# A change to a kernel

A Trainium2 kernel in Tile. Each change is traced through the code before it is run; then its result is given, and at the end why.

## The inputs

From the reference program:

~~~python
D_MODEL = 1024
BATCH = 1
SEQ = 512
DEPTH = 2
N_MIXERS = 2
HEAD_DIM = 64
ATTN_HEADS = D_MODEL // HEAD_DIM
ATTN_WIDTH = ATTN_HEADS * HEAD_DIM
DILATED_GROUPS = ((128, 1), (512, 4), (2048, 16))
N_GROUPS_A = len(DILATED_GROUPS)
ATTN_IN_COLS = 3 * N_GROUPS_A * ATTN_WIDTH + ATTN_WIDTH
REL_BUCKETS = 32
REL_MAX_DIST = 2048
SSM_WIDTH = D_MODEL
SSM_GROUP = 16
SSM_N_GROUPS = SSM_WIDTH // SSM_GROUP
SSM_STATE = 64
N_ATTN_LAYERS = (DEPTH + 1) // 2
N_SSM_LAYERS = DEPTH // 2
EPS = 1e-6
NEG = -1e30
DEPTH_2 = 4
N_MIXERS_2 = 3
N_A = (DEPTH_2 + 2) // N_MIXERS_2
N_B = (DEPTH_2 + 1) // N_MIXERS_2
N_C = DEPTH_2 // N_MIXERS_2
DA_HEADS = 8
DA_HEAD_DIM = 64
DA_QK = 2 * DA_HEADS * DA_HEAD_DIM
DA_V = DA_HEADS * 2 * DA_HEAD_DIM
HG_EXPAND = 128
HG_HEADS = D_MODEL // HG_EXPAND
HG_KDIM = HG_EXPAND
HG_VDIM = D_MODEL // HG_HEADS
HG_FDIM = HG_HEADS * HG_KDIM
HG_CHUNK = 64
SW_Q_HEADS = 16
SW_KV_HEADS = 2
SW_HEAD_DIM = 64
SW_GROUP = SW_Q_HEADS // SW_KV_HEADS
def setup_inputs(seed=0):
    out = dict(first_inputs(seed))
    for name, value in second_inputs(seed + 1).items():
        if name != "x":
            out[name + "_2"] = value
    return out
def setup_inputs(seed=0):
    import zlib
    import numpy as np
    out = dict(_drawn_inputs(seed))
    spreads = {}
    factors = {'ssm_a_re': 8.0,
     'ssm_b_glu': 8.0,
     'hg_lower_bound_2': 8.0,
     'da_subln_2': 8.0,
     'hg_gnorm_2': 8.0,
     'sw_sinks_2': 8.0}
    for name, (base, spread) in spreads.items():
        noise = np.random.default_rng([zlib.crc32(name.encode()), seed]).standard_normal(out[name].shape)
        drawn = base * np.exp(spread * noise) if base else spread * noise
        out[name] = jnp.asarray(drawn.astype(out[name].dtype))
    for name, factor in factors.items():
        out[name] = (out[name] * factor).astype(out[name].dtype)
    return out
~~~

## The kernel

This version passes the check below. Parts that the changes do not touch are left out, as marked.

~~~python
import math
from contextlib import ExitStack
import numpy as np
import concourse.bass as bass
import concourse.tile as tile
from concourse import mybir
from concourse._compat import with_exitstack
F32 = mybir.dt.float32
F32R = mybir.dt.float32r
ACTF = mybir.ActivationFunctionType
ALU = mybir.AluOpType
AX = mybir.AxisListType
P = 128
S = 512
D = 1024
TB = S // P
KT = D // P
ALPHA = 8.0 ** 0.25
BIG = 1e30
class Core:
    def __init__(self, ctx, tc):
        self.tc = tc
        nc = self.nc = tc.nc
        def pool(name, bufs, **k):
            return ctx.enter_context(tc.tile_pool(name=name, bufs=bufs, **k))
        PS = bass.MemoryType.PSUM
        self.const = pool("const", 1)
# ... lines 28 to 34 stand in the diff
        self.ps_mm = pool("ps_mm", 3, space=PS)
        self.ps_sc = pool("ps_sc", 2, space=PS)
# ... lines 37 to 42 stand in the diff
        nc.gpsimd.affine_select(out=self.ident, in_=ones, pattern=[[-1, P]], compare_op=ALU.is_equal,
                                fill=0.0, base=0, channel_multiplier=1)
        self.mhalf = self.const.tile([P, 4], F32, name="mhalf")
        nc.gpsimd.memset(self.mhalf, -0.5)
# ... lines 47 to 52 stand in the diff
    def g(self, shape, dt=F32, name="g"):
        return self.gp.tile(shape, dt, tag="g", name=self.nm(name))
    def t2(self, shape, dt=F32, name="t"):
        return self.t2p.tile(shape, dt, tag="t2", name=self.nm(name))
    def small(self, shape, name, bufs=None):
        return self.sm.tile(shape, F32, tag=name, name=self.nm(name), bufs=bufs)
    def psum(self, shape, pool, name="ps"):
# ... lines 60 to 66 stand in the diff
        self.nc.vector.tensor_tensor(out=lo, in0=src, in1=hi.bitcast(F32), op=ALU.subtract)
    def chunk(self, pieces, kt, cols):
        nc = self.nc
        raw = self.wraw.tile([P, kt, cols], F32, tag="w", name=self.nm("wr"))
        c = 0
        for w in pieces:
            n = w.shape[1]
            nc.sync.dma_start(out=raw[:, :, c:c + n], in_=w.rearrange("(k p) c -> p k c", p=P))
            c += n
        hi = self.whi.tile([P, kt, cols], F32R, tag="w", name=self.nm("wh"))
        lo = self.wlo.tile([P, kt, cols], F32R, tag="w", name=self.nm("wl"))
        self.split(raw, hi, lo)
        return hi, lo
    def mm3(self, ps, a, b, start, stop):
        nc = self.nc
        nc.tensor.matmul(ps, lhsT=a[0], rhs=b[0], start=start, stop=False)
        nc.tensor.matmul(ps, lhsT=a[0], rhs=b[1], start=False, stop=False)
# ... lines 84 to 102 stand in the diff
        for tp in range(2):
            ps = self.psum([P, 2, 256], self.ps_mm, "mm")
            for j in range(2):
                for k in range(KT):
                    self.mm3(ps[:, j, :], self.xT(k, toks[2 * tp + j]), (wh[:, k, :], wl[:, k, :]),
                             k == 0, k == KT - 1)
            epi(tp, ps)
    def down(self, X, w, epi):
        ch = [self.chunk([w[:, n * 512:n * 512 + 512]], 4, 512) for n in range(2)]
        for tb in range(TB):
            for n in range(2):
                ps = self.psum([P, 512], self.ps_mm, "mm")
                for k in range(4):
                    self.mm3(ps, X(k, slice(tb * P, tb * P + P)), (ch[n][0][:, k, :], ch[n][1][:, k, :]),
                             k == 0, k == 3)
                epi(tb, n, ps)
    def trans(self, out, in_):
        n = in_.shape[0]
        self.nc.tensor.transpose(out, in_, self.ident[:n, :n])
    def to_x(self, src, tb, qs=(0, 1)):
        for q in qs:
            ps = self.psum([P, 4, P], self.ps_tr, "tr")
            for j in range(4):
                k = q * 4 + j
                self.trans(ps[:, j, :], src[:, k * P:(k + 1) * P])
            sl = (slice(None), slice(q * 4, q * 4 + 4), slice(tb * P, tb * P + P))
            self.split(ps, self.xh[sl], self.xl[sl])
    def rstd(self, out, var, eps):
        n = var.shape[1]
        ve = self.small([P, n], f"ve{n}")
        self.nc.vector.tensor_scalar(out=ve, in0=var, scalar1=eps, scalar2=None, op0=ALU.add)
        self.nc.gpsimd.tensor_tensor(out=out, in0=ve, in1=self.mhalf[:, :n], op=ALU.pow)
    def moments(self, x):
        st = self.small([P, 2, 6], "bnst")
        mv = self.small([P, 2], "bnmv")
        for c in range(2):
            self.nc.vector.bn_stats(out=st[:, c, :], in_=x[:, c * 512:(c + 1) * 512])
        self.nc.vector.bn_aggr(out=mv, in_=st)
        return mv
    def rms_rstd(self, x):
        mv = self.moments(x)
        ms = self.small([P, 1], "ms")
        self.nc.vector.scalar_tensor_tensor(out=ms, in0=mv[:, 0:1], scalar=mv[:, 0:1], in1=mv[:, 1:2],
                                            op0=ALU.mult, op1=ALU.add)
        rs = self.small([P, 1], "rs")
        self.rstd(rs, ms, 1e-6)
        return rs
    def layer_norm(self, x, gb, bb):
        nc = self.nc
        mv = self.moments(x)
        rs = self.small([P, 1], "rs")
        self.rstd(rs, mv[:, 1:2], 1e-5)
        nc.vector.scalar_tensor_tensor(out=x, in0=x, scalar=mv[:, 0:1], in1=gb, op0=ALU.subtract, op1=ALU.mult)
        nc.vector.scalar_tensor_tensor(out=x, in0=x, scalar=rs, in1=bb, op0=ALU.mult, op1=ALU.add)
    def residual(self, tb, n, ps, first):
        sl = slice(n * 512, n * 512 + 512)
# ... lines 159 to 164 left out
    def out_proj(self, G, w, ln_g, ln_b):
        gb = bb = None
        for st in range(2):
            def epi(tb, n, ps):
                self.residual(tb, n, ps, st == 0)
                if st == 1 and n == 1:
                    self.layer_norm(self.h[tb], gb, bb)
                    self.to_x(self.h[tb], tb)
# ... lines 173 to 179 stand in the diff
            us = []
            def up(m, ps):
                if m == 0:
                    us.append((self.g([P, 2, S], F32R, "uh"), self.g([P, 2, S], F32R, "ul")))
                r = self.t2([P, S])
                nc.scalar.activation(out=r, in_=ps, func=ACTF.Relu)
# ... lines 186 to 223 stand in the diff
                for j in range(2):
                    tb = 2 * tp + j
                    sg = self.t2([P, 256])
# ... lines 227 to 237 stand in the diff
        rb = self.small([33, 16], "rb", 1)
        nc.gpsimd.memset(rb[32:33, :], 1.0)
# ... lines 240 to 243 left out
        for c in range(0, L, 512):
            n = min(512, L - c)
            ps = self.psum([16, n], self.ps_av)
            nc.tensor.matmul(ps, lhsT=rb, rhs=oh[:, c:c + n], start=True, stop=True)
            nc.vector.tensor_copy(v[:, c:c + n], ps)
        d = self.dram.tile([32, 16, L], F32, name=self.nm("bvd"))
        nc.sync.dma_start(out=d.rearrange("r h l -> h r l"), in_=v[:, None, :].to_broadcast([16, 32, L]))
        return d
    def bias_tile(self, out, d, h0, nh, off, n):
        L = d.shape[2]
# ... lines 254 to 257 left out
    def att_pair(self, qk, bias, vals, nm, l, seed, o_out):
        nc = self.nc
        lo = min(c for c, _ in vals)
        ex = []
        for m in range(2):
            ps = self.psum([P, 2, 256], self.ps_sc, "sc")
            s = self.t2([P, 2, 256], name="s")
            for e in range(2):
                h = 2 * m + e
                for c, a, b in qk(m, e):
                    nc.tensor.matmul(ps[:, e, c:c + b.shape[-1]], lhsT=a, rhs=b, start=True, stop=True)
                nc.vector.tensor_tensor_reduce(out=s[:, e, lo:], in0=ps[:, e, lo:], in1=bias[:, h, lo:], scale=1.0,
                                               scalar=seed[:, h:h + 1] if seed is not None else 3e38,
                                               op0=ALU.add, op1=ALU.min, accum_out=nm[:, h:h + 1])
                nc.scalar.activation(out=s[:, e, lo:], in_=s[:, e, lo:], func=ACTF.Exp, scale=-1.0,
                                     bias=nm[:, h:h + 1], accum_out=l[:, h:h + 1])
            ex.append(s)
        pts = []
        for i, (c, _) in enumerate(vals):
            ps = self.psum([P, 4, P], self.ps_tr, "tr")
            for h in range(4):
                self.trans(ps[:, h, :], ex[h // 2][:, h % 2, c:c + P])
            pt = self.t2([P, 4, P], name="pt")
            if i % 2:
                nc.vector.tensor_copy(pt, ps)
            else:
                nc.scalar.copy(pt, ps)
            pts.append(pt)
        po = self.psum([P, 4, 64], self.ps_av, "av")
        for h in range(4):
# ... lines 288 to 294 stand in the diff
            c0 = which * 3072 + g * 1024 + q * 256
            return w_in[:, c0:c0 + 256]
        for qd in range(4):
            b0 = self.g([P, 4, 256], name="b0")
            self.bias_tile(b0, d1, 4 * qd, 4, 127, 256)
            b12 = self.g([P, 4, 256], name="b12")
            self.bias_tile(b12[:, :, 0:128], d1, 4 * qd, 4, 384 + 127, 128)
            self.bias_tile(b12[:, :, 128:256], d1, 4 * qd, 4, 640 + 127, 128)
            Q, K, V = {}, {}, {}
            for g in range(3):
                V[g] = self.g([P, TB, 256], name="v")
                self.projT(col(2, g, qd), lambda tp, ps: nc.scalar.copy(V[g][:, 2 * tp:2 * tp + 2, :], ps),
# ... lines 307 to 312 left out
                self.projF([col(0, g, qd)], 256, lambda m, ps: nc.scalar.mul(dst(Q[g], m), view(ps), -0.125))
                self.projF([col(1, g, qd)], 256, lambda m, ps: nc.vector.tensor_copy(dst(K[g], m), view(ps)))
                if g == 1:
                    continue
                st = self.small([P, TB, 2, 4], f"st{min(g, 1)}", 2)
                O = self.g([P, TB, 256], name="O")
                for u in range(TB):
                    us = slice(u * P, u * P + P)
                    if g == 0:
                        def qk(m, e):
                            r = slice(64 * e, 64 * e + 64)
# ... lines 324 to 327 left out
                    else:
                        def qk(m, e):
                            r = slice(64 * e, 64 * e + 64)
                            return [(128 * i, Q[1 + i][r, m, us], K[1 + i][r, m, us]) for i in range(2)]
                        vals = [(128 * i, (lambda i: lambda h: V[1 + i][:, u, h * 64:h * 64 + 64])(i))
# ... lines 333 to 338 stand in the diff
                    st1, O1 = st, O
            zs = self.g([P, 2, S], name="zs")
            self.projF([w_in[:, 9216 + qd * 256:9472 + qd * 256]], 256,
                       lambda m, ps: nc.scalar.activation(out=zs[:, m, :], in_=ps, func=ACTF.Silu))
            for i, (st, other, O) in enumerate(((st0, st1, O0), (st1, st0, O1))):
                ps = self.psum([8, 4, P], self.ps_av, "x8")
# ... lines 345 to 352 left out
                po = self.psum([P, TB, 2, 4], self.ps_av, "xo")
                for u in range(TB):
                    self.trans(po[:, u, :, :].rearrange("p a h -> p (a h)"), x8[:, u * P:u * P + P])
                e = self.small([P, 2, TB, 4], "me", 2)
                mn = self.small([P, TB, 4], "mn", 2)
                nc.vector.tensor_tensor(out=mn, in0=st[:, :, 0, :], in1=po[:, :, 0, :], op=ALU.min)
                nc.vector.tensor_tensor(out=e[:, 0], in0=mn, in1=st[:, :, 0, :], op=ALU.subtract)
                nc.vector.tensor_tensor(out=e[:, 1], in0=mn, in1=po[:, :, 0, :], op=ALU.subtract)
                nc.scalar.activation(out=e, in_=e, func=ACTF.Exp)
                den = self.small([P, TB, 4], "den", 2)
                nc.vector.tensor_tensor(out=den, in0=e[:, 1], in1=po[:, :, 1, :], op=ALU.mult)
                nc.vector.tensor_tensor(out=mn, in0=e[:, 0], in1=st[:, :, 1, :], op=ALU.mult)
# ... lines 365 to 368 left out
                nc.vector.tensor_tensor(out=Ov, in0=Ov,
                                        in1=den.rearrange("p u (h o) -> p (u h) o", o=1).to_broadcast([P, 16, 64]),
                                        op=ALU.mult)
            for m in range(2):
                ms = slice(m * P, m * P + P)
                p0 = self.psum([P, TB, P], self.ps_tr, "tr")
                p1 = self.psum([P, TB, P], self.ps_tr, "tr")
                for u in range(TB):
                    self.trans(p0[:, u, :], O0[:, u, ms])
                for u in range(TB):
                    self.trans(p1[:, u, :], O1[:, u, ms])
                t = self.t2([P, S])
                nc.scalar.copy(t, p0.rearrange("p u t -> p (u t)"))
# ... lines 382 to 390 stand in the diff
        for tb in range(TB):
            rs = self.rms_rstd(self.h[tb])
            nc.vector.scalar_tensor_tensor(out=self.h[tb], in0=self.h[tb], scalar=rs, in1=gb,
# ... lines 394 to 400 stand in the diff
        for t in ts:
            hi, lo = self.g([P, 2, S], F32R, "gh"), self.g([P, 2, S], F32R, "gl")
# ... lines 403 to 405 left out
    def load_h(self, x, tbs=range(TB)):
        if self.h is None:
            self.h = [None] * TB
        for tb in tbs:
            self.h[tb] = self.g([P, D], name="h")
            self.nc.gpsimd.dma_start(out=self.h[tb], in_=x[tb * P:tb * P + P])
    def out_proj_rms(self, Gst, w, post_g, x, next_g, spill=None):
        nc = self.nc
        y = [self.g([P, D], name="y") for _ in range(TB)]
        for st in range(2):
            if st == 1:
                gb = self.bcast(post_g)
                nb = self.bcast(next_g) if next_g is not None else None
                self.load_h(x)
            def epi(tb, n, ps):
                sl = slice(n * 512, n * 512 + 512)
                if st == 0:
                    nc.scalar.copy(y[tb][:, sl], ps)
                    return
                nc.vector.tensor_tensor(out=y[tb][:, sl], in0=y[tb][:, sl], in1=ps, op=ALU.add)
                if n == 0:
                    return
                rs = self.rms_rstd(y[tb])
                h = self.h[tb]
                nc.vector.scalar_tensor_tensor(out=y[tb], in0=y[tb], scalar=rs, in1=gb, op0=ALU.mult, op1=ALU.mult)
                nc.vector.tensor_tensor(out=h, in0=h, in1=y[tb], op=ALU.add)
                if nb is None:
                    self.to_x(h, tb)
                    return
                if spill is not None:
                    nc.gpsimd.dma_start(out=spill[tb * P:tb * P + P], in_=h)
                rs = self.rms_rstd(h)
                nc.vector.scalar_tensor_tensor(out=y[tb], in0=h, scalar=rs, in1=nb, op0=ALU.mult, op1=ALU.mult)
                self.to_x(y[tb], tb)
            self.down(Gst(st), w[st * 512:st * 512 + 512], epi)
    def diff_attention(self, w_in, lam, subln, d2, lam_init, g_out):
# ... lines 442 to 453 left out
        sub = self.small([P, 128], "sub", 1)
        nc.gpsimd.dma_start(out=sub, in_=subln.partition_broadcast(P))
        nc.vector.tensor_scalar(out=sub, in0=sub, scalar1=1.0 - lam_init, scalar2=None, op0=ALU.mult)
        for qd in range(4):
            bt = [self.g([P, 2, S], name="bt") for _ in range(2)]
# ... lines 459 to 466 left out
            for u in range(TB):
                us = slice(u * P, u * P + P)
                nk = u * P + P
                c0 = S - nk
                nm, l = self.small([P, 4], "nm"), self.small([P, 4], "l")
                ot = self.t2([P, 256], name="ot")
                for m in range(2):
# ... lines 474 to 495 left out
                    pt = self.t2([P, 4, P], name="pt")
# ... lines 497 to 501 left out
                    ms, rs = self.small([P, 1], "ms"), self.small([P, 1], "rs")
# ... lines 503 to 512 left out
    def swa(self, w_in, sinks, d2, g_out):
        nc = self.nc
        ns = self.small([P, 16], "ns", 1)
        nc.gpsimd.dma_start(out=ns, in_=sinks.partition_broadcast(P))
        nc.vector.tensor_scalar(out=ns, in0=ns, scalar1=-1.0, scalar2=None, op0=ALU.mult)
        V = self.g([P, TB, P], name="v")
# ... lines 519 to 529 left out
        for qd in range(4):
# ... lines 531 to 535 left out
            for u in range(TB):
# ... lines 537 to 543 left out
                nm, l = self.small([P, 4], "nm"), self.small([P, 4], "l")
# ... lines 545 to 567 left out
        ps = self.psum([P, 4, 8], self.ps_av, "lb")
# ... lines 569 to 572 left out
        mx, sm = t[:, 0, :], t[:, 1, :]
# ... lines 574 to 585 left out
    def hgrn(self, w_in, gnorm, lower, masks, g_out):
# ... lines 587 to 595 left out
        for qd in range(4):
            cs = lambda i: w_in[:, i * 1024 + qd * 256:i * 1024 + qd * 256 + 256]
            q, k, G = (self.g([P, 2, S], name=n) for n in "qkG")
# ... lines 599 to 617 left out
    def hgrn_head(self, q, k, G, V, sg, gn, mk, out_h, out_l):
        nc = self.nc
        A = self.t2([P, TB, P], name="A")
        ps = self.psum([P, TB, P], self.ps_sc, "lv")
# ... lines 622 to 655 left out
        dec = self.small([P, TB, 1], "dec")
        nc.scalar.activation(out=dec, in_=Gt[:, :, P - 1:P], func=ACTF.Exp)
        ps = self.psum([P, 3, P], self.ps_tr, "tr")
# ... lines 659 to 661 left out
        nc.scalar.copy(Kt, ps)
        ps = self.psum([P, 3, P], self.ps_av, "st")
# ... lines 664 to 670 left out
        po = self.psum([P, TB, P], self.ps_av, "av")
# ... lines 672 to 676 left out
        ms, rs = self.small([P, TB], "ms4"), self.small([P, TB], "rs4")
        for u in range(TB):
            nc.scalar.activation(out=o[:, u, :], in_=po[:, u, :], func=ACTF.Square, accum_out=ms[:, u:u + 1])
        nc.vector.tensor_scalar(out=ms, in0=ms, scalar1=1.0 / P, scalar2=None, op0=ALU.mult)
        self.rstd(rs, ms, 1e-6)
        nc.vector.tensor_tensor(out=o, in0=po, in1=rs.rearrange("p (u o) -> p u o", o=1).to_broadcast([P, TB, P]),
                                op=ALU.mult)
        ps = self.psum([P, TB, P], self.ps_tr, "tr")
# ... lines 685 to 690 left out
    def swap_halves(self, out, in_):
        self.nc.scalar.copy(out[0:64], in_[64:128])
        self.nc.vector.tensor_copy(out[64:128], in_[0:64])
    def cmul(self, outr, outi, ar, ai, br, bi, t):
        V = self.nc.vector
        V.tensor_tensor(out=outr, in0=ar, in1=br, op=ALU.mult)
        V.tensor_tensor(out=t, in0=ai, in1=bi, op=ALU.mult)
        V.tensor_tensor(out=outr, in0=outr, in1=t, op=ALU.subtract)
# ... lines 699 to 719 stand in the diff
            self.trans(ps, t)
            V.tensor_copy(dst, ps)
        nc.gpsimd.dma_start(out=dt, in_=log_dt.partition_broadcast(P))
# ... lines 723 to 735 stand in the diff
            V.tensor_scalar(out=n, in0=ph, scalar1=1 / (2 * math.pi), scalar2=magic, op0=ALU.mult, op1=ALU.add)
            V.tensor_scalar(out=n, in0=n, scalar1=-magic, scalar2=None, op0=ALU.add)
            c1, c2 = 6.28125, 0.0019350051879882812
            for c in (c1, c2, 2 * math.pi - c1 - c2):
                V.scalar_tensor_tensor(out=ph, in0=n, scalar=-c, in1=ph, op0=ALU.mult, op1=ALU.add)
            V.scalar_tensor_tensor(out=y2, in0=ph, scalar=0.25, in1=ph, op0=ALU.mult, op1=ALU.mult)
            for t, co in ((ps_, cs), (pc, cc)):
                V.tensor_scalar(out=t, in0=y2, scalar1=co[0], scalar2=None, op0=ALU.mult)
                for c in co[1:]:
                    V.scalar_tensor_tensor(out=t, in0=t, scalar=c, in1=y2, op0=ALU.add, op1=ALU.mult)
            V.scalar_tensor_tensor(out=ps_, in0=ps_, scalar=1.0, in1=ph, op0=ALU.add, op1=ALU.mult)
# ... lines 747 to 754 stand in the diff
            V.tensor_copy(PR[:, tau, :], AC[:, a, :])
            V.tensor_copy(PI[:, tau, :], AS[:, a, :])
        for o, n, a in ((3, 1, 1), (5, 3, 2)):
            b = [t[:, a:a + 1, :].to_broadcast([P, n, NG]) for t in (AC, AS)]
# ... lines 759 to 768 stand in the diff
        V.tensor_tensor(out=den, in0=den, in1=t1, op=ALU.add)
        V.reciprocal(out=den, in_=den)
        V.tensor_tensor(out=fr, in0=PI[:, 1, :], in1=aim, op=ALU.mult)
        V.scalar_tensor_tensor(out=t1, in0=PR[:, 1, :], scalar=-1.0, in1=are, op0=ALU.add, op1=ALU.mult)
        V.tensor_tensor(out=fr, in0=fr, in1=t1, op=ALU.add)
        V.tensor_tensor(out=fr, in0=fr, in1=den, op=ALU.mult)
        V.tensor_tensor(out=fi, in0=PI[:, 1, :], in1=are, op=ALU.mult)
        V.scalar_tensor_tensor(out=t1, in0=PR[:, 1, :], scalar=-1.0, in1=aim, op0=ALU.add, op1=ALU.mult)
        V.tensor_tensor(out=fi, in0=fi, in1=t1, op=ALU.subtract)
        V.tensor_tensor(out=fi, in0=fi, in1=den, op=ALU.mult)
        V.tensor_scalar(out=fi, in0=fi, scalar1=sgn, scalar2=None, op0=ALU.mult)
        eye16 = sc("eye16", 16)
# ... lines 781 to 793 stand in the diff
            self.swap_halves(bs, b)
            bc = lambda v: v[:, gs, None].to_broadcast([P, 8, 16])
            V.tensor_tensor(out=bb, in0=b, in1=bc(fr), op=ALU.mult)
            V.tensor_tensor(out=bs, in0=bs, in1=bc(fi), op=ALU.mult)
# ... lines 798 to 804 stand in the diff
            ps = self.psum([P, P], self.ps_av, "cT")
            self.trans(ps, cn)
            V.tensor_scalar(out=cg, in0=ps, scalar1=nsgn, scalar2=None, op0=ALU.mult)
# ... lines 808 to 862 stand in the diff
        bg = self.small([P, 8], "bg", 1)
        nc.gpsimd.dma_start(out=bg, in_=b_glu.rearrange("(f p) -> p f", p=P))
        ud = self.dram.tile([8, P, S], F32, name="s5u")
        yd = self.dram.tile([8, P, S], F32, name="s5y")
        G = self.pairs()
        zs = [self.g([P, 2, S], name="zs") for _ in range(4)]
        def u_epi(ft, ps):
            us = self.t2([P, 8, 64], name="us")
            nc.scalar.copy(us, ps.rearrange("p (k s) -> p s k", s=8))
            nc.gpsimd.dma_start(out=ud[ft], in_=us.rearrange("p s k -> p (s k)"))
            self.s5_groups(ft, T, ud, yd, G[ft // 2][0][:, ft % 2, :], G[ft // 2][1][:, ft % 2, :])
        for c in range(4):
            self.projF([w_in[:, c * 256:c * 256 + 256]], 256, lambda m, ps: u_epi(2 * c + m, ps))
        for c in range(4):
            self.projF([w_in[:, 1024 + c * 256:1280 + c * 256]], 256,
                       lambda m, ps: nc.scalar.activation(out=zs[c][:, m, :].rearrange("p (s k) -> p s k", k=64),
                                                          in_=ps.rearrange("p (k s) -> p s k", s=8), func=ACTF.Silu))
        def glu(ft, ps):
            sg = self.t2([P, S], name="sg")
            nc.scalar.activation(out=sg, in_=ps, func=ACTF.Sigmoid, bias=bg[:, ft:ft + 1])
            y = self.t2([P, S], name="y")
            gh, gl = (t[:, ft % 2, :].bitcast(F32) for t in G[ft // 2])
            V.tensor_tensor(out=y, in0=gh, in1=gl, op=ALU.add)
            V.tensor_tensor(out=y, in0=y, in1=sg, op=ALU.mult)
            V.tensor_tensor(out=sg.rearrange("p (k s) -> p s k", s=8), in0=y.rearrange("p (s k) -> p s k", k=64),
                            in1=zs[ft // 2][:, ft % 2, :].rearrange("p (s k) -> p s k", k=64), op=ALU.mult)
            self.split(sg, self.xh[:, ft, :], self.xl[:, ft, :])
        for c in range(4):
            self.projF([w_glu[:, c * 256:c * 256 + 256]], 256, lambda m, ps: glu(2 * c + m, ps), X=self.of_pairs(G))
    def s5_groups(self, ft, T, ud, yd, out_h, out_l):
        nc = self.nc
        V = nc.vector
        mi, mo, w = (self.g([P, 8, P], name=n) for n in ("mi", "mo", "w"))
        nc.sync.dma_start(out=mi, in_=T["mi"][ft])
        nc.sync.dma_start(out=mo, in_=T["mo"][ft])
        ct, st, u = (self.t2([P, 8, 64], name=n) for n in ("ct", "st", "u"))
        nc.sync.dma_start(out=ct.rearrange("p g k -> p (g k)"), in_=T["ct"][ft])
        nc.sync.dma_start(out=st.rearrange("p g k -> p (g k)"), in_=T["st"][ft])
        kp, uu, yy = T["kp"][ft], ud[ft], yd[ft]
        for i in range(8):
            nc.sync.dma_start(out=w[16 * i:16 * i + 16],
                              in_=bass.AP(tensor=kp.tensor, offset=kp.offset + 16 * i,
# ... lines 905 to 913 left out
        V.tensor_tensor(out=f, in0=pf, in1=ct, op=ALU.mult)
        V.tensor_tensor(out=fs, in0=fs, in1=st, op=ALU.mult)
        V.tensor_tensor(out=f, in0=f, in1=fs, op=ALU.add)
        rt = self.t2([P, 8, 64], name="rt")
        V.tensor_copy(rt, T["r8"][:, 8 * ft:8 * ft + 8].rearrange("p (g o) -> p g o", o=1).to_broadcast([P, 8, 64]))
        nc.gpsimd.memset(rt[:, :, 0:1], 0.0)
        fl = lambda t: t.rearrange("p g k -> p (g k)")
        V.tensor_tensor_scan(out=fl(f), data0=fl(rt), data1=fl(f), initial=0.0, op0=ALU.mult, op1=ALU.add)
        self.swap_halves(fs, f)
        V.tensor_tensor(out=f, in0=f, in1=ct, op=ALU.mult)
        V.tensor_tensor(out=fs, in0=fs, in1=st, op=ALU.mult)
        V.tensor_tensor(out=f, in0=f, in1=fs, op=ALU.subtract)
        py = self.psum([P, 8, 64], self.ps_sc, "y")
# ... lines 927 to 930 left out
        nc.scalar.copy(ys, py)
# ... lines 932 to 936 left out
        nc.gpsimd.dma_start(out=yt, in_=yd[ft])
# ... lines 938 to 970 left out
    oh2 = np.concatenate([onehot(r, r >= 0, 128), onehot(w, (w >= 0) & (w < 128), 128)], axis=1)
    return {"oh1": oh1, "oh2": oh2, "lmask": level_masks()}
# ... lines 973 to 986 stand in the diff
    for i in range(4):
        G = c.pairs()
        j = i // 3
        if i % 3 == 0:
            c.diff_attention(a["da_w_in_2"][j], a["da_lambda_2"][j], a["da_subln_2"][j], d2,
                             0.8 - 0.6 * math.exp(-0.3 * i), G)
            w_out = a["da_w_out_2"][j]
        elif i % 3 == 1:
            c.hgrn(a["hg_w_in_2"][j], a["hg_gnorm_2"][j], a["hg_lower_bound_2"], a["lmask"], G)
            w_out = a["hg_w_out_2"][j]
        else:
# ... lines 998 to 1005 stand in the diff
        "da_lambda_2", "da_subln_2", "da_w_out_2", "hg_w_in_2", "hg_gnorm_2", "hg_w_out_2", "sw_w_in_2",
        "sw_sinks_2", "sw_w_out_2", "ln_g_2", "ln_b_2", "w_up_2", "w_down_2", "w_ple_2", "w_ple_gate_2"]
def kernel(**inputs):
# ... lines 1009 to 1012 left out
    for name, a in [(n, inputs[n]) for n in _INS] + list(constants().items()):
        a = np.ascontiguousarray(a)
        arrays[f"in_{name}_dram"] = a
        aps[name] = nc.dram_tensor(f"in_{name}_dram", a.shape, mybir.dt.from_np(a.dtype), kind="ExternalInput").ap()
# ... lines 1017 to 1021 left out
~~~

## The check

Each version is built for the chip and then run in the instruction-level simulator with its race detector on. The run must end, and the outputs must be finite and agree with the reference within bounds. A version can fail by a data race, a semaphore race, a deadlock, NaN or inf, wrong values, a read of memory that it has not written, or a refusal by the build. The simulator fills memory that was never written with NaN and refuses most reads of bytes that still belong to an earlier tile. Tile gives a tile its slot at its first write; tiles of one tag take their slots in the order in which the code first writes them, while other ready work may be reordered; a deadlock over slots is found when the kernel is built.

## Change 1, to the kernel above

~~~diff
--- before.py
+++ after.py
@@ -28,7 +28,6 @@
         self.wraw = pool("wraw", 2)
         self.whi = pool("whi", 3)
         self.wlo = pool("wlo", 3)
-        self.gp = pool("gp", 20)
         self.t2p = pool("t2p", 8)
         self.sm = pool("sm", 4)
         self.dram = pool("dram", 1, space=bass.MemoryType.DRAM)
@@ -37,6 +36,7 @@
         self.ps_tr = pool("ps_tr", 2, space=PS)
         self.ps_av = pool("ps_av", 1, space=PS)
         self.n = 0
+        self.stage = None
         ones = self.const.tile([P, P], F32, name="ones")
         self.ident = self.const.tile([P, P], F32, name="ident")
         nc.gpsimd.memset(ones, 1.0)
@@ -47,6 +47,19 @@
         self.xh = self.const.tile([P, KT, S], F32R, name="xh")
         self.xl = self.const.tile([P, KT, S], F32R, name="xl")
         self.h = None
+        self.bg = None
+    def open_stage(self, slots, tables=False):
+        if self.stage is not None:
+            self.stage.close()
+        self.stage = ExitStack()
+        self.gp = self.stage.enter_context(self.tc.tile_pool(name=f"gp{slots}", bufs=slots))
+        if tables:
+            self.tb = self.stage.enter_context(self.tc.tile_pool(name="tb", bufs=1))
+    def tb1(self, shape, name, bufs=1, tag=None):
+        return self.tb.tile(shape, F32, tag=tag or name, name=self.nm(name), bufs=bufs)
+    def tick(self):
+        if self.bg is not None and next(self.bg, True):
+            self.bg = None
     def nm(self, s):
         self.n += 1
         return f"{s}_{self.n}"
@@ -60,7 +73,7 @@
         return pool.tile(shape, F32, tag="ps", name=self.nm(name))
     def bcast(self, vec, name="bc"):
         t = self.g([P, vec.shape[0]], name=name)
-        self.nc.gpsimd.dma_start(out=t, in_=vec.partition_broadcast(P))
+        self.nc.sync.dma_start(out=t, in_=vec.partition_broadcast(P))
         return t
     def split(self, src, hi, lo):
         self.nc.scalar.copy(hi, src)
@@ -84,19 +97,28 @@
         nc.tensor.matmul(ps, lhsT=a[1], rhs=b[0], start=False, stop=stop)
     def xT(self, k, sl):
         return self.xh[:, k, sl], self.xl[:, k, sl]
-    def projF(self, pieces, cols, epi, X=None, halves=1):
+    def projF(self, pieces, cols, epi, X=None):
         X = X or self.xT
         wh, wl = self.chunk(pieces, KT, cols)
-        pss = [self.psum([P, S], self.ps_mm, "mm") for m in range(cols // P)] if halves > 1 else None
-        for hf in range(halves):
-            ts = slice(hf * S // halves, (hf + 1) * S // halves)
-            for m in range(cols // P):
-                ps = pss[m] if pss else self.psum([P, S], self.ps_mm, "mm")
-                for k in range(KT):
+        for m in range(cols // P):
+            ps = self.psum([P, S], self.ps_mm, "mm")
+            ms = slice(m * P, m * P + P)
+            for k in range(KT):
+                self.mm3(ps, (wh[:, k, ms], wl[:, k, ms]), X(k, slice(0, S)), k == 0, k == KT - 1)
+            epi(m, ps)
+    def projF_halves(self, ws, epis):
+        ch = [self.chunk([w], KT, 256) for w in ws]
+        pss = [[self.psum([P, S], pool, "mm") for m in range(2)] for pool in (self.ps_sc, self.ps_mm)]
+        for hf in range(2):
+            ts = slice(hf * 256, hf * 256 + 256)
+            for c in range(2):
+                for m in range(2):
                     ms = slice(m * P, m * P + P)
-                    self.mm3(ps[:, ts], (wh[:, k, ms], wl[:, k, ms]), X(k, ts), k == 0, k == KT - 1)
-                if hf == halves - 1:
-                    epi(m, ps)
+                    for k in range(KT):
+                        self.mm3(pss[c][m][:, ts], (ch[c][0][:, k, ms], ch[c][1][:, k, ms]), self.xT(k, ts),
+                                 k == 0, k == KT - 1)
+                    if hf == 1:
+                        epis[c](m, pss[c][m])
     def projT(self, w, epi, toks=None):
         toks = toks or [slice(i * P, i * P + P) for i in range(TB)]
         wh, wl = self.chunk([w], KT, 256)
@@ -173,7 +195,7 @@
             if st == 1:
                 gb, bb = self.bcast(ln_g, "lng"), self.bcast(ln_b, "lnb")
             self.down(lambda k, ts: G(4 * st + k, ts), w[st * 512:st * 512 + 512], epi)
-    def ffn(self, w_up, w_down, ln_g, ln_b):
+    def ffn(self, w_up, w_down, ln_g, ln_b, p, w_ple):
         nc = self.nc
         gb = bb = None
         for st in range(8):
@@ -186,38 +208,52 @@
                 u = self.t2([P, S])
                 nc.vector.tensor_tensor(out=u, in0=r, in1=r, op=ALU.mult)
                 self.split(u, us[-1][0][:, m, :], us[-1][1][:, m, :])
-            for c in range(2):
-                c0 = st * 512 + c * 256
-                self.projF([w_up[:, c0:c0 + 256]], 256, up, halves=2 if st == 0 else 1)
+            if st == 0:
+                self.projF_halves([w_up[:, 0:256], w_up[:, 256:512]], [up, up])
+            else:
+                for c in range(2):
+                    c0 = st * 512 + c * 256
+                    self.projF([w_up[:, c0:c0 + 256]], 256, up)
+            if st == 6:
+                pp = self.ple_prepare(p)
             def epi(tb, n, ps):
                 self.residual(tb, n, ps, st == 0)
                 if st == 7 and n == 1:
                     self.layer_norm(self.h[tb], gb, bb)
-                    self.to_x(self.h[tb], tb)
+                    if tb:
+                        self.to_x(self.h[tb - 1], tb - 1)
             if st == 7:
                 gb, bb = self.bcast(ln_g, "lng"), self.bcast(ln_b, "lnb")
             self.down(lambda k, ts: (us[k // 2][0][:, k % 2, ts], us[k // 2][1][:, k % 2, ts]),
                       w_down[st * 512:st * 512 + 512], epi)
-    def ple(self, p, w_ple, w_gate, last, out=None):
+        e = self.ple_product(*pp, w_ple)
+        self.to_x(self.h[3], 3)
+        return e
+    def ple_prepare(self, p):
         nc = self.nc
         pt = self.g([P, TB, 256], name="p")
-        nc.gpsimd.dma_start(out=pt, in_=p.rearrange("(b p) c -> p b c", p=P))
+        nc.sync.dma_start(out=pt, in_=p.rearrange("(b p) c -> p b c", p=P))
         ph, pl = self.g([P, 2, S], F32R, "ph"), self.g([P, 2, S], F32R, "pl")
         for k in range(2):
-            ps = self.psum([P, TB, P], self.ps_tr, "tr")
+            ps = self.psum([P, TB, P], self.ps_sc, "tr")
             for tb in range(TB):
                 self.trans(ps[:, tb, :], pt[:, tb, k * P:k * P + P])
             self.split(ps.rearrange("p b t -> p (b t)"), ph[:, k, :], pl[:, k, :])
+        return ph, pl
+    def ple_product(self, ph, pl, w_ple):
         wh, wl = self.chunk([w_ple], 2, 1024)
         e = [self.g([P, D], name="ple") for _ in range(TB)]
         for tb in range(TB):
             ts = slice(tb * P, tb * P + P)
             for n in range(2):
                 ns = slice(n * 512, n * 512 + 512)
-                ps = self.psum([P, 512], self.ps_mm, "mm")
+                ps = self.psum([P, 512], self.ps_sc, "mm")
                 for k in range(2):
                     self.mm3(ps, (ph[:, k, ts], pl[:, k, ts]), (wh[:, k, ns], wl[:, k, ns]), k == 0, k == 1)
-                nc.scalar.copy(e[tb][:, ns], ps)
+                self.nc.scalar.copy(e[tb][:, ns], ps)
+        return e
+    def ple(self, e, w_gate, last, out=None):
+        nc = self.nc
         for c in range(4):
             cs = slice(c * 256, c * 256 + 256)
             def epi(tp, ps):
@@ -227,11 +263,11 @@
                     nc.scalar.activation(out=sg, in_=ps[:, j, :], func=ACTF.Sigmoid)
                     nc.vector.tensor_tensor(out=sg, in0=sg, in1=e[tb][:, cs], op=ALU.mult)
                     nc.vector.tensor_tensor(out=self.h[tb][:, cs], in0=self.h[tb][:, cs], in1=sg, op=ALU.add)
-                    if last:
-                        if c == 3:
-                            nc.scalar.dma_start(out=out[tb * P:tb * P + P], in_=self.h[tb])
-                    elif c == 3:
-                        self.to_x(self.h[tb], tb)
+                    if c == 3:
+                        if last:
+                            nc.sync.dma_start(out=out[tb * P:tb * P + P], in_=self.h[tb])
+                        else:
+                            self.to_x(self.h[tb], tb)
             self.projT(w_gate[:, cs], epi)
     def bias_vectors(self, rel_bias, onehot, L):
         nc = self.nc
@@ -288,7 +324,7 @@
             for i, (c, v) in enumerate(vals):
                 nc.tensor.matmul(po[:, h, :], lhsT=pts[i][:, h, :], rhs=v(h), start=(i == 0), stop=(i == len(vals) - 1))
         o_out(po)
-    def dilated(self, w_in, d1, g_out, between=None):
+    def dilated(self, w_in, d1, g_out):
         nc = self.nc
         res = [slice(r, S, 4) for r in range(4)]
         def col(which, g, q):
@@ -333,6 +369,7 @@
                                 for i in range(2)]
                     self.att_pair(qk, b0 if g == 0 else b12, vals, st[:, u, 0, :], st[:, u, 1, :], None,
                                   lambda po: nc.scalar.copy(O[:, u, :], po.rearrange("p h d -> p (h d)")))
+                    self.tick()
                 if g == 0:
                     st0, O0 = st, O
                 else:
@@ -382,9 +419,7 @@
                 tv = t.rearrange("p (j r) -> p r j", r=4)
                 nc.vector.tensor_tensor(out=tv, in0=tv, in1=p1, op=ALU.add)
                 nc.vector.tensor_tensor(out=g_out[qd][:, m, :], in0=t, in1=zs[:, m, :], op=ALU.mult)
-            if between and qd == 0:
-                between()
-    def mixer_a(self, x, pre_g, post_g, w_in, w_out, d1, next_g, spill=None, between=None):
+    def mixer_a(self, x, pre_g, post_g, w_in, w_out, d1, next_g, spill=None):
         nc = self.nc
         self.load_h(x)
         gb = self.bcast(pre_g)
@@ -394,7 +429,9 @@
                                            op0=ALU.mult, op1=ALU.mult)
             self.to_x(self.h[tb], tb)
         G = [self.g([P, 2, S], name="G") for _ in range(4)]
-        self.dilated(w_in, d1, G, between)
+        self.dilated(w_in, d1, G)
+        while self.bg is not None:
+            self.tick()
         self.out_proj_rms(lambda st: self.split_pairs(G[2 * st:2 * st + 2]), w_out, post_g, x, next_g, spill)
     def split_pairs(self, ts):
         out = []
@@ -699,21 +736,22 @@
         V.tensor_tensor(out=outi, in0=ar, in1=bi, op=ALU.mult)
         V.tensor_tensor(out=t, in0=ai, in1=br, op=ALU.mult)
         V.tensor_tensor(out=outi, in0=outi, in1=t, op=ALU.add)
-    def s5_tables(self, a_re, a_im, log_dt, b_re, b_im, c_re, c_im, d_skip):
+    def s5_tables(self, T, a_re, a_im, log_dt, b_re, b_im, c_re, c_im, d_skip):
         nc = self.nc
         V = nc.vector
         NG, NA = 64, 9
-        T = {n: self.dram.tile(s, F32, name="s5" + n) for n, s in (
-            ("mi", [8, P, 8, P]), ("mo", [8, P, 8, P]), ("kp", [8, P, 240]), ("ct", [8, P, S]), ("st", [8, P, S]))}
+        T.update({n: self.dram.tile(s, F32, name="s5" + n) for n, s in (
+            ("mi", [8, P, 8, P]), ("mo", [8, P, 8, P]), ("kp", [8, P, 240]), ("ct", [8, P, S]), ("st", [8, P, S]))})
         def sc(name, n=NG):
-            return self.small([P, n], name, 1)
-        are, aim, dt, x, r8 = sc("are"), sc("aim"), sc("dt"), sc("ax"), sc("r8")
+            return self.tb1([P, n], name)
+        are, aim, dt, x = sc("are"), sc("aim"), sc("dt"), sc("ax")
+        r8 = self.small([P, NG], "r8", 1)
         sgn, nsgn = sc("sgn", 1), sc("nsgn", 1)
         V.memset(sgn[0:64], -1.0)
         V.memset(sgn[64:128], 1.0)
         V.tensor_scalar(out=nsgn, in0=sgn, scalar1=-1.0, scalar2=None, op0=ALU.mult)
         for src, dst in ((a_re, are), (a_im, aim)):
-            t = self.t2([NG, P], name="an")
+            t = self.tb1([NG, P], "w", 6)
             for i in range(2):
                 nc.gpsimd.dma_start(out=t[:, i * 64:i * 64 + 64], in_=src)
             ps = self.psum([P, NG], self.ps_av, "at")
@@ -723,13 +761,15 @@
         nc.scalar.activation(out=dt, in_=dt, func=ACTF.Exp)
         V.tensor_tensor(out=x, in0=are, in1=dt, op=ALU.mult)
         nc.scalar.activation(out=r8, in_=x, func=ACTF.Exp, scale=8.0)
-        AC, AS = self.g([P, NA, NG], name="AC"), self.g([P, NA, NG], name="AS")
+        T["r8"] = r8
+        yield
+        AC, AS = self.tb1([P, NA, NG], "AC"), self.tb1([P, NA, NG], "AS")
         cs = [1 / 6227020800, -1 / 39916800, 1 / 362880, -1 / 5040, 1 / 120, -1 / 6]
         cc = [1 / 479001600, -1 / 3628800, 1 / 40320, -1 / 720, 1 / 24, -1 / 2]
         magic = 12582912.0
-        for hf in range(2):
-            gs = slice(32 * hf, 32 * hf + 32)
-            ph, n, y2, ps_, pc = (self.t2([P, NA, 32], name="an%d" % i) for i in range(5))
+        for hf in range(4):
+            gs = slice(16 * hf, 16 * hf + 16)
+            ph, n, y2, ps_, pc = (self.tb1([P, NA, 16], "w", 6) for i in range(5))
             V.tensor_tensor(out=ph[:, 0, :], in0=aim[:, gs], in1=dt[:, gs], op=ALU.mult)
             for j in range(1, NA):
                 V.tensor_scalar(out=ph[:, j, :], in0=ph[:, j - 1, :], scalar1=2.0, scalar2=None, op0=ALU.mult)
@@ -747,8 +787,9 @@
             V.scalar_tensor_tensor(out=AS[:, :, gs], in0=pc, scalar=1.0, in1=ps_, op0=ALU.add, op1=ALU.mult)
             V.scalar_tensor_tensor(out=pc, in0=ps_, scalar=-0.5, in1=ps_, op0=ALU.mult, op1=ALU.mult)
             V.tensor_scalar(out=AC[:, :, gs], in0=pc, scalar1=1.0, scalar2=None, op0=ALU.add)
-        PR, PI = self.g([P, NA, NG], name="PR"), self.g([P, NA, NG], name="PI")
-        tmp = self.t2([P, 3, NG], name="ptmp")
+            yield
+        PR, PI = self.tb1([P, NA, NG], "PR"), self.tb1([P, NA, NG], "PI")
+        tmp = self.tb1([P, 3, NG], "w", 6)
         V.memset(PR[:, 0, :], 1.0)
         V.memset(PI[:, 0, :], 0.0)
         for tau, a in ((1, 0), (2, 1), (4, 2), (8, 3)):
@@ -759,10 +800,11 @@
             self.cmul(PR[:, o:o + n, :], PI[:, o:o + n, :], PR[:, 1:1 + n, :], PI[:, 1:1 + n, :], b[0], b[1],
                       tmp[:, :n, :])
         for tau in range(1, NA):
-            m = self.t2([P, NG], name="mag")
+            m = self.tb1([P, NG], "w", 6)
             nc.scalar.activation(out=m, in_=x, func=ACTF.Exp, scale=float(tau))
             V.tensor_tensor(out=PR[:, tau, :], in0=PR[:, tau, :], in1=m, op=ALU.mult)
             V.tensor_tensor(out=PI[:, tau, :], in0=PI[:, tau, :], in1=m, op=ALU.mult)
+        yield
         fr, fi, den, t1 = sc("fr"), sc("fi"), sc("aden"), sc("at1")
         V.tensor_tensor(out=den, in0=are, in1=are, op=ALU.mult)
         V.tensor_tensor(out=t1, in0=aim, in1=aim, op=ALU.mult)
@@ -781,13 +823,13 @@
         V.tensor_reduce(out=eye16, in_=self.ident.rearrange("p (j c) -> p c j", c=16), axis=AX.X, op=ALU.add)
         dv = sc("dv", 8)
         nc.gpsimd.dma_start(out=dv, in_=d_skip.rearrange("(f p) -> p f", p=P))
-        def outer(t, v, w):
-            return (v[:, :, None, :].to_broadcast([P, 4, 8, 16]),
-                    w.rearrange("p t g -> p g t")[:, :, :, None].to_broadcast([P, 4, 8, 16]))
+        def outer(v, w):
+            return (v[:, :, None, :].to_broadcast([P, 2, 8, 16]),
+                    w.rearrange("p t g -> p g t")[:, :, :, None].to_broadcast([P, 2, 8, 16]))
         for ft in range(8):
             g0 = ft * 8
             gs = slice(g0, g0 + 8)
-            bx = self.t2([P, 4, 8, 16], name="bx")
+            bx = self.tb1([P, 4, 8, 16], "bx")
             b, bs, bb, bbs = (bx[:, i] for i in range(4))
             for i, src in enumerate((b_re, b_im)):
                 nc.gpsimd.dma_start(out=b[64 * i:64 * i + 64], in_=src[gs].rearrange("g p c -> p g c"))
@@ -798,7 +840,7 @@
             V.tensor_tensor(out=bb, in0=bb, in1=bs, op=ALU.add)
             self.swap_halves(bbs, bb)
             V.tensor_scalar(out=bbs, in0=bbs, scalar1=sgn, scalar2=None, op0=ALU.mult)
-            cx = self.t2([P, 4, P], name="cx")
+            cx = self.tb1([P, 4, P], "cx")
             cn, cg, cw, kt = (cx[:, i] for i in range(4))
             for i, src in enumerate((c_re, c_im)):
                 nc.gpsimd.dma_start(out=cn[:, 64 * i:64 * i + 64], in_=src[gs].rearrange("g c p -> (g c) p"))
@@ -808,55 +850,59 @@
             self.swap_halves(cw, ps)
             cg, cw = (t.rearrange("p (g c) -> p g c", c=16) for t in (cg, cw))
             pk = self.psum([P, 8, 16], self.ps_av, "kT")
-            for hf in range(2):
-                hs = slice(4 * hf, 4 * hf + 4)
-                ws = slice(g0 + 4 * hf, g0 + 4 * hf + 4)
-                co, ck, t = (self.t2([P, 4, 8, 16], name="co") for _ in range(3))
-                a, w = outer(co, cg[:, hs, :], PR[:, 1:9, ws])
+            for hf in range(4):
+                hs = slice(2 * hf, 2 * hf + 2)
+                ws = slice(g0 + 2 * hf, g0 + 2 * hf + 2)
+                co, ck, t = (self.tb1([P, 2, 8, 16], "w", 6) for _ in range(3))
+                a, w = outer(cg[:, hs, :], PR[:, 1:9, ws])
                 V.tensor_tensor(out=co, in0=a, in1=w, op=ALU.mult)
-                a, w = outer(co, cw[:, hs, :], PI[:, 1:9, ws])
+                a, w = outer(cw[:, hs, :], PI[:, 1:9, ws])
                 V.tensor_tensor(out=t, in0=a, in1=w, op=ALU.mult)
                 V.tensor_tensor(out=co, in0=co, in1=t, op=ALU.subtract)
                 nc.gpsimd.dma_start(out=T["mo"][ft][:, hs, :], in_=co.rearrange("p g t c -> p g (t c)"))
                 V.tensor_copy(ck[:, :, 0, :], cg[:, hs, :])
                 V.tensor_copy(ck[:, :, 1:8, :], co[:, :, 0:7, :])
-                for j in range(4):
-                    nc.tensor.matmul(pk[:, 4 * hf + j, :], lhsT=ck[:, j].rearrange("p t c -> p (t c)"),
-                                     rhs=bb[:, 4 * hf + j, :], start=True, stop=True)
-                bt, t = (self.t2([P, 4, 8, 16], name="bt") for _ in range(2))
-                a, w = outer(bt, bb[:, hs, :], PR[:, 0:8, ws])
+                for j in range(2):
+                    nc.tensor.matmul(pk[:, 2 * hf + j, :], lhsT=ck[:, j].rearrange("p t c -> p (t c)"),
+                                     rhs=bb[:, 2 * hf + j, :], start=True, stop=True)
+                bt, t = (self.tb1([P, 2, 8, 16], "w", 6) for _ in range(2))
+                a, w = outer(bb[:, hs, :], PR[:, 0:8, ws])
                 V.tensor_tensor(out=bt, in0=a, in1=w, op=ALU.mult)
-                a, w = outer(bt, bbs[:, hs, :], PI[:, 0:8, ws])
+                a, w = outer(bbs[:, hs, :], PI[:, 0:8, ws])
                 V.tensor_tensor(out=t, in0=a, in1=w, op=ALU.mult)
                 V.tensor_tensor(out=bt, in0=bt, in1=t, op=ALU.add)
-                ps = self.psum([P, 4, P], self.ps_tr, "tr")
-                for j in range(4):
+                ps = self.psum([P, 2, P], self.ps_tr, "tr")
+                for j in range(2):
                     self.trans(ps[:, j, :], bt[:, j].rearrange("p t c -> p (t c)"))
-                mi = self.t2([P, 4, P], name="mi")
+                mi = self.tb1([P, 2, P], "w", 6)
                 nc.scalar.copy(mi, ps)
                 nc.gpsimd.dma_start(out=T["mi"][ft][:, hs, :], in_=mi)
+                yield
             V.tensor_copy(kt, pk.rearrange("p g c -> p (g c)"))
             ps = self.psum([P, P], self.ps_av, "kt")
             self.trans(ps, kt)
-            kp = self.t2([P, 240], name="kp")
+            kp = self.tb1([P, 240], "w", 6)
             nc.gpsimd.memset(kp[:, 0:112], 0.0)
             nc.scalar.copy(kp[:, 112:240], ps)
             V.scalar_tensor_tensor(out=kp[:, 112:128], in0=eye16, scalar=dv[:, ft:ft + 1], in1=kp[:, 112:128],
                                    op0=ALU.mult, op1=ALU.add)
             nc.gpsimd.dma_start(out=T["kp"][ft], in_=kp)
-            ct, st = self.t2([P, 8, 64], name="ct"), self.t2([P, 8, 64], name="st")
-            t = self.t2([P, 8, 32], name="ctmp")
-            V.memset(ct[:, :, 0:1], 1.0)
-            V.memset(st[:, :, 0:1], 0.0)
-            for j in range(6):
-                n = 1 << j
-                ab = [v[:, 3 + j, gs].rearrange("p (g o) -> p g o", o=1).to_broadcast([P, 8, n]) for v in (AC, AS)]
-                self.cmul(ct[:, :, n:2 * n], st[:, :, n:2 * n], ct[:, :, 0:n], st[:, :, 0:n], ab[0], ab[1], t[:, :, 0:n])
-            V.tensor_scalar(out=st, in0=st, scalar1=nsgn, scalar2=None, op0=ALU.mult)
-            nc.gpsimd.dma_start(out=T["ct"][ft], in_=ct.rearrange("p g k -> p (g k)"))
-            nc.gpsimd.dma_start(out=T["st"][ft], in_=st.rearrange("p g k -> p (g k)"))
-        T["r8"] = r8
-        return T
+            for hf in range(2):
+                hs = slice(4 * hf, 4 * hf + 4)
+                ws = slice(g0 + 4 * hf, g0 + 4 * hf + 4)
+                ct, st, t = (self.tb1([P, 4, 64], "w", 6) for _ in range(3))
+                V.memset(ct[:, :, 0:1], 1.0)
+                V.memset(st[:, :, 0:1], 0.0)
+                for j in range(6):
+                    n = 1 << j
+                    ab = [v[:, 3 + j, ws].rearrange("p (g o) -> p g o", o=1).to_broadcast([P, 4, n])
+                          for v in (AC, AS)]
+                    self.cmul(ct[:, :, n:2 * n], st[:, :, n:2 * n], ct[:, :, 0:n], st[:, :, 0:n], ab[0], ab[1],
+                              t[:, :, 0:n])
+                V.tensor_scalar(out=st, in0=st, scalar1=nsgn, scalar2=None, op0=ALU.mult)
+                for n, v in (("ct", ct), ("st", st)):
+                    nc.gpsimd.dma_start(out=T[n][ft][:, 256 * hf:256 * hf + 256], in_=v.rearrange("p g k -> p (g k)"))
+            yield
     def s5(self, w_in, w_glu, b_glu, T):
         nc = self.nc
         V = nc.vector
@@ -973,14 +1019,16 @@
 @with_exitstack
 def blocks(ctx: ExitStack, tc: tile.TileContext, a: dict, out: bass.AP):
     c = Core(ctx, tc)
+    c.open_stage(16, True)
+    ctx.callback(lambda: c.stage.close())
     d1 = c.bias_vectors(a["rel_bias"], a["oh1"], 896)
     T = {}
-    def between():
-        T.update(c.s5_tables(*[a["ssm_" + n][0] for n in (
-            "a_re", "a_im", "log_dt", "b_re", "b_im", "c_re", "c_im", "d")]))
+    c.bg = c.s5_tables(T, *[a["ssm_" + n][0] for n in (
+        "a_re", "a_im", "log_dt", "b_re", "b_im", "c_re", "c_im", "d")])
     x1 = c.dram.tile([S, D], F32, name="x1")
     c.mixer_a(a["x"][0], a["attn_pre_norm"][0], a["attn_post_norm"][0], a["attn_w_in"][0], a["attn_w_out"][0], d1,
-              a["ssm_pre_norm"][0], x1, between)
+              a["ssm_pre_norm"][0], x1)
+    c.open_stage(20)
     c.s5(a["ssm_w_in"][0], a["ssm_w_glu"][0], a["ssm_b_glu"][0], T)
     d2 = c.bias_vectors(a["rel_bias_2"], a["oh2"], 1024)
     c.out_proj_rms(lambda st: lambda k, ts: c.xT(4 * st + k, ts), a["ssm_w_out"][0], a["ssm_post_norm"][0], x1, None)
@@ -998,8 +1046,9 @@
             c.swa(a["sw_w_in_2"][j], a["sw_sinks_2"][j], d2, G)
             w_out = a["sw_w_out_2"][j]
         c.out_proj(c.of_pairs(G), w_out, a["ln_g_2"][i, 0], a["ln_b_2"][i, 0])
-        c.ffn(a["w_up_2"][i], a["w_down_2"][i], a["ln_g_2"][i, 1], a["ln_b_2"][i, 1])
-        c.ple(a["p_2"][i, 0], a["w_ple_2"][i], a["w_ple_gate_2"][i], i == 3, out[0])
+        e = c.ffn(a["w_up_2"][i], a["w_down_2"][i], a["ln_g_2"][i, 1], a["ln_b_2"][i, 1],
+                  a["p_2"][i, 0], a["w_ple_2"][i])
+        c.ple(e, a["w_ple_gate_2"][i], i == 3, out[0])
 _INS = ["x", "rel_bias", "attn_pre_norm", "attn_w_in", "attn_w_out", "attn_post_norm", "ssm_pre_norm", "ssm_w_in",
         "ssm_a_re", "ssm_a_im", "ssm_log_dt", "ssm_b_re", "ssm_b_im", "ssm_c_re", "ssm_c_im", "ssm_d", "ssm_w_glu",
         "ssm_b_glu", "ssm_w_out", "ssm_post_norm", "p_2", "rel_bias_2", "hg_lower_bound_2", "da_w_in_2",
~~~

### Trace

**Step 1. Hunks in order.**
- Core: `gp` leaves the constructor. `open_stage` opens `gp{slots}` and `tb` in an ExitStack. `tb1` and `tick` are new.
- `bcast`: the DMA moves from gpsimd to sync.
- `projF` loses `halves`. `projF_halves` holds 2 `ps_sc` and 2 `ps_mm` tiles.
- `ffn`: `ple_prepare` runs at st 6, `to_x` is delayed by one tb, and `ple_product` runs at the end. Both ple parts move to `ps_sc`.
- `ple`: the output DMA moves to sync.
- `dilated` and `mixer_a`: `tick()` follows each `att_pair`, then a drain loop.
- `s5_tables`: becomes a generator with tiles in `tb` (tag "w", 6 slots), smaller slices and yields.
- `blocks`: `open_stage(16, True)`, then `open_stage(20)` after `mixer_a`.

**Step 2. `tick`.** A bare `yield` gives None, so `bg` stays set. Exhaustion gives True and clears it. The yields number 1 + 4 + 1 + 8×(4+1) = 46. The ticks number 4 qd × 2 (g=0 and g=2) × 4 u = 32. The drain loop runs the rest before `out_proj_rms`.

**Step 3. Which PSUM tile lives across a yield?**
- `at`, `cT`, `kt` and the `tr` tile are written and read inside one segment.
- `pk = self.psum([P, 8, 16], self.ps_av, "kT")` is different. It is first written at hf=0 by `nc.tensor.matmul(pk[:, 2 * hf + j, :], ...)`. The `yield` stands inside the hf loop.
- `pk` is written again at hf=1, 2 and 3. It is read only after the fourth yield, by `V.tensor_copy(kt, pk...)`.
- `ps_av = pool("ps_av", 1, space=PS)`, and `psum` gives every tile `tag="ps"`, so the pool has one slot.

**Step 4. The ticks run by hand.**
- Tick 1 (qd0, g0, u0): `are`, `aim`, `r8`.
- Ticks 2–5 (qd0 g0 u1–u3, g2 u0): angle slices hf 0–3.
- Tick 6 (g2, u1): PR and PI.
- Tick 7 (g2, u2): `fr`, `fi`, then ft=0. `cT` is written, then read by the `cg` scale and `swap_halves(cw, ps)`, and released. `pk` takes the `ps_av` slot with columns j=0,1, and the generator yields.
- Next in code comes `att_pair` for g2, u3, with `po = self.psum([P, 4, 64], self.ps_av, "av")` and its matmuls.

`po` needs the slot that `pk` holds. Can the rest of `pk` run ahead of `po`, since other ready work may be reordered? Two things decide it: the first-write order within each tag, and the data dependencies.

**Step 5. What the remainder of `pk` needs.**
- The hf=1 matmuls (tick 8) need `ck`, which needs "w" slots, plus `cg`, `cw`, `PR`, `PI` and `bb`. None of these depend on `po`.
- Each hf takes 6 "w" tiles: co, ck, t, bt, t, mi. With 6 slots, hf+1's `co` reuses the slot of hf's `co`, which the `mo` DMA and the `ck` copy release.
- hf+1's `ck` needs hf's `ck` released, which happens after the `pk` matmuls of hf.
- `ck` at hf=2 comes after `mi` of hf=1 in first-write order of tag "w". `mi` is written by `nc.scalar.copy(mi, ps)`, where `ps` is a `ps_tr` tile.
- So `pk` at hf=2 waits on the `ps_tr` tile of tick 8, and `pk` at hf=3 waits on the `ps_tr` tile of tick 9.

**Step 6. The `ps_tr` order.**
- Tick 8's `tr` follows the two `tr` tiles of `att_pair` g2 u3. Those release on the copy into `pt`. The `pt` tiles are t2 tiles (8 slots), and s, s, pt, pt fit, so tick 8's `tr` can be written without `po`.
- Tick 9 comes after `att_pair` of qd1 g0 u0. Between ticks 8 and 9 the code writes, in tag order, `p0` and `p1` of qd0: `self.trans(p0[:, u, :], O0[:, u, ms])` and the same for `O1`.
- `O1[:, 3, :]` is written by `nc.scalar.copy(O[:, u, :], po...)` from the blocked `po`. `O0` and `O1` are also rescaled through `x8` and `xo`, both `ps_av` tiles that come after `pk` and `po`.
- The transposes into `p0` and `p1` read `O` after that rescale, so their first write needs `po`, `x8` and `xo`.

**Step 7. The cycle.**
1. `po` (g2 u3) waits for `pk`'s release.
2. That release needs `tensor_copy(kt, pk)`, which needs the hf=3 matmuls.
3. Those need `ck` of hf=3 (tick 10), written after `mi` of hf=2 in tag "w".
4. That `mi` needs tick 9's `ps_tr` tile.
5. That tile is first written after `p0` and `p1` of qd0.
6. `p0` and `p1` need `O0` and `O1` rescaled through `xo`, and `O1` needs `po`.

Every edge is a data dependency, a tag-order edge or the wait for the one `ps_av` slot, so no reordering breaks the cycle. It is a slot deadlock, and the build reports that kind.

**Step 8. Does an earlier refusal come first? SBUF in stage 1, per partition.**
- Weights: 8 × 8 KiB = 64. `xh`/`xl`: 32. `gp`: 16 × 4 = 64. `t2`: 8 × 2 = 16 (printed shapes are at most 2 KiB). `ones`, `ident`, `mhalf`: about 1.1. Sum about 177 KiB.
- `tb`: AC, AS, PR and PI at 2304 B = 9216; `bx` and `cx` = 4096; "w" 6 × 1024 = 6144; eight [P,64] scalars = 2048; small ones under 0.3 KiB. Sum about 21.5 KB.
- The passing version held 20 `gp` slots (80 KiB) and about ten scalar tiles in `sm` (about 2.2 KiB) that now sit in `tb`. Net growth is about 21 − 16 − 2.2, roughly 3 KiB.
- The full `sm` total depends on left-out lines, so the sum cannot be formed. The known part is about 198 KiB, against about 208 usable by the Trainium skill, "SBUF — State Buffer". A refusal is not shown.

**Step 9. Is 16 enough for `gp`?**
- In `dilated`, the live tiles are G×4, b0, b12, V, Q, K, O0, O1 and zs. At g=2 of the last quad that is 3 (`G` of the earlier quads) + b12 + O0 + V1, Q1, K1, V2, Q2, K2 + O = 12, within 16.
- In `out_proj_rms`, they are G 4, y 4, split pairs 4, gb, nb and h 4. G0 and G1 are freed after the st 0 split, and G2 and G3 after theirs. Live at st 1: y 4 + pairs 4 + 2 + h 4 = 14.
- After `open_stage(20)`, `out_proj_rms` reloads `h` from `x1` through `load_h`. `r8` stays in `sm`, and the tables are in DRAM.

**Step 10. `projF_halves`.** Each tile has its own bank. A group at hf=1 starts with `start=True` after the hf=0 group on that bank has finished. The Trainium skill, "PSUM — Partial Sum Buffer", says this clears bits and not data, so the first half survives. `up` appends at m==0 for c=0 and then c=1, so `us[k // 2]` is indexed correctly. Two `chunk`s take 2 of the 3 `whi` slots.

**Step 11. Delayed `to_x`.** At st 7, tb=1..3 transpose h[0..2] after their layer norms. `self.to_x(self.h[3], 3)` covers the last block before `ple` reads `xT`. `down` reads `us`, not `xh`. The `gp` load is h 4 + us 4 + ph/pl 2 + gb/bb 2 + e 4, plus one G set at most, within 20.

**Step 12. New operands and indices.** The sync DMAs are fp32 to fp32 with no cast. `T[n][ft][:, 256*hf:...]` covers columns 0–511, and `hs` and `ws` cover g0..g0+7 in both the pairs and the quads. `gs` of 16 × 4 covers the 64 groups. The angle segment needs 5 "w" tiles of the 6.

**Step 13. Weighing.** The cycle of step 7 follows from printed lines and holds on every schedule, and it is met at build time. A space refusal is possible but not shown. The forecast is a deadlock over the single `ps_av` slot, held by `pk` across the yields.

Verdict before the run: it deadlocks (chance of passing: 7 in 100).

### Result

The version deadlocked.

~~~text
DeadlockException: Deadlock detected!
Tile bx_344_2238 (needed by I-2239, InstDMACopy from kernel.py::835) is waiting for a slot of tag 'bx' of pool 'tb' (bufs=1); all of that tag's slots are held by bx_215_1463.
Tile cx_345_2249 (needed by I-2250, InstDMACopy from kernel.py::846) is waiting for a slot of tag 'cx' of pool 'tb' (bufs=1); all of that tag's slots are held by cx_216_1474.
Tile sub_3875_24586 (needed by I-24587, InstDMACopy from kernel.py::492) is waiting for a slot of tag 'sub' of pool 'sm' (bufs=1); all of that tag's slots are held by sub_1408_9036.
Tile av_234_1539 (needed by I-1540, InstMatmult from kernel.py::325) is waiting for a slot of tag 'ps' of pool 'ps_av' (bufs=1); all of that tag's slots are held by kT_218_1482.
Tile wh_364_2391 (needed by I-2393, InstTensorCopy from kernel.py::79) is waiting for a slot of tag 'w' of pool 'whi' (bufs=3); all of that tag's slots are held by wh_277_1833, wh_282_1891, wh_357_2283.
Tile mm_280_1863 (needed by I-1864, InstMatmult from kernel.py::95) is waiting for a slot of tag 'ps' of pool 'ps_mm' (bufs=3); all of that tag's slots are held by mm_272_1729, mm_273_1779, mm_279_1837.
Tile wr_374_2506 (needed by I-2507, InstDMACopy from kernel.py::87) is waiting for a slot of tag 'w' of pool 'wraw' (bufs=2); all of that tag's slots are held by wr_363_2389, wr_368_2447.
If the tiles on a line above must be live at the same time, raise bufs= for their tag or give some of them another tag.
  line 1067, in kernel: with tile.TileContext(nc) as tc:
~~~

## Trying a fix

Step 7 found this cycle: `av_234_1539`, the `po` of `att_pair`, waits for the only `ps_av` slot, held by `kT_218_1482`, the `pk` kept across the new yields. The waits on `bx_215_1463` and `cx_216_1474` follow. `pk` must be drained into `kt` before each yield.

~~~diff
--- before.py
+++ after.py
@@ -850,5 +850,4 @@
             self.swap_halves(cw, ps)
             cg, cw = (t.rearrange("p (g c) -> p g c", c=16) for t in (cg, cw))
-            pk = self.psum([P, 8, 16], self.ps_av, "kT")
             for hf in range(4):
                 hs = slice(2 * hf, 2 * hf + 2)
@@ -863,7 +862,9 @@
                 V.tensor_copy(ck[:, :, 0, :], cg[:, hs, :])
                 V.tensor_copy(ck[:, :, 1:8, :], co[:, :, 0:7, :])
+                pk = self.psum([P, 2, 16], self.ps_av, "kT")
                 for j in range(2):
-                    nc.tensor.matmul(pk[:, 2 * hf + j, :], lhsT=ck[:, j].rearrange("p t c -> p (t c)"),
+                    nc.tensor.matmul(pk[:, j, :], lhsT=ck[:, j].rearrange("p t c -> p (t c)"),
                                      rhs=bb[:, 2 * hf + j, :], start=True, stop=True)
+                V.tensor_copy(kt[:, 32 * hf:32 * hf + 32], pk.rearrange("p g c -> p (g c)"))
                 bt, t = (self.tb1([P, 2, 8, 16], "w", 6) for _ in range(2))
                 a, w = outer(bb[:, hs, :], PR[:, 0:8, ws])
@@ -879,5 +880,4 @@
                 nc.gpsimd.dma_start(out=T["mi"][ft][:, hs, :], in_=mi)
                 yield
-            V.tensor_copy(kt, pk.rearrange("p g c -> p (g c)"))
             ps = self.psum([P, P], self.ps_av, "kt")
             self.trans(ps, kt)
~~~

Each `pk` now holds two groups and is copied into its 32 columns of `kt` before the yield, so the four copies fill all 128 columns and no PSUM tile crosses a tick. `kt` lies in `cx`, which already lives through the whole `ft`. The 6 "w" slots are unchanged. The remaining risk is a second fault behind the deadlock: `gp` peaks near its 16 slots in `out_proj_rms`, and the stage pools are closed and `gp` alone is reopened midway. Chance of passing: 77 in 100.

The patched version passed the check.

The run bears out the cause and the forecast: with `pk` drained before each `yield`, the build and check pass, though nothing was run on a chip. The patch cures the fault and keeps the ticks and pools; one copy into `kt` becomes four. The doubts about `gp` and the reopened stage did not come true. The generator's other printed PSUM tiles are read before the next `yield`, so none needs the same mend.

## Why change 1 failed

The rule comes from the check's description: a tile takes its slot at its first write, and tiles of one tag are first written in code order. A tile that holds the only slot of its tag must therefore not need, for its release, anything that waits on the next tile of that tag. Before the change `s5_tables` ran in one piece through `between()`, so no attention code stood between the first write of `pk` and its read.

On a chip. The build stops while the instructions are being ordered, so no program exists and nothing reaches a chip.

On a chip. The build stops while the instructions are being ordered, so no program exists and nothing reaches a chip.

The trace in hindsight. The trace's forecast was right: steps 3, 4 and 7 named the holder, the waiter and the cycle. The counts of 46 yields and 32 ticks hold.

Step 5's pairing of slots, "hf+1's `ck` needs hf's `ck` released" and the like for `co`, is false: a tile may take any free slot of its tag, and the other five "w" tiles of hf free slots too. The cycle does not use that pairing.

Step 11's "plus one G set at most, within 20" is false as a sum: a `pairs()` set is used as four hi/lo pairs (`G[ft // 2][0]` and `[1]` for ft 0 to 7), eight tiles, which with the 16 listed would give 24. The bound holds because `G` is last read in `out_proj`, before `ffn`.

Step 9's 14 at st 1 is the count after the split; `gb`, `nb` and `h` are written first, so while `G3` is being split the count is likely 15, still within 16.

Steps 8, 9 and 11, and step 6 on the `x8`/`xo` rescale, rested partly on left-out lines; the edge from `po` to `O1` to `p1` is printed. The patched version keeps the same pools and passed, which settles the doubts on SBUF space and `gp` slots.

To carry over. When a routine becomes a generator interleaved with other code, list the tiles live across each `yield`. For each tag that the interleaved code also uses and whose slots can all be held, check whether the release of every holder depends, by data, tag order or another slot, on the waiting tile. Here the tag had one slot.
